# A change to a kernel

A Trainium2 kernel in Tile for eight cores. Each change is traced through the code before it is run; then its result is given, and at the end why.

## The inputs

From the reference program:

~~~python
D_MODEL = 1024
BATCH = 1
SEQ = 1024
DEPTH = 1
CHUNK = 64
N_MEM = 256
EPS = 1e-6
ROPE_THETA = 10000.0
NEG = -1e30
A_HEADS = 4
A_DK = 64
A_DV = 2 * A_DK
A_QK_W = A_HEADS * 2 * A_DK
A_WIDTH = A_HEADS * A_DV
Q_BLOCK = 128
B_HEADS = 8
B_DH = 64
B_WIDTH = B_HEADS * B_DH
B_LEFT_CHUNKS = 8
B_MAX_REL = 256
X_HEADS = 4
X_DH = D_MODEL // X_HEADS
D_FF = -(-(8 * D_MODEL) // (3 * 256)) * 256
OFF_QA = 0
OFF_KA = OFF_QA + A_QK_W
OFF_VA = OFF_KA + A_QK_W
OFF_QB = OFF_VA + A_WIDTH
OFF_KB = OFF_QB + B_WIDTH
OFF_VB = OFF_KB + B_WIDTH
OFF_GA = OFF_VB + B_WIDTH
OFF_GB = OFF_GA + D_MODEL
IN_COLS = OFF_GB + D_MODEL
kernel_name = "hybrid_diffattn_chunkband_memxattn_swiglu"
_drawn_inputs = setup_float32
def setup_float32(seed: int = 0) -> dict:
    key = jax.random.key(0)
    ks = jax.random.split(key, 24)
    nrm = lambda k, shape, sc: jax.random.normal(k, shape, jnp.float32) * sc
    gain = lambda k, shape: 1.0 + 0.05 * jax.random.normal(k, shape, jnp.float32)
    L = DEPTH
    return {
        "x": nrm(ks[0], (BATCH, SEQ, D_MODEL), 1.0),
        "mem": nrm(ks[1], (BATCH, N_MEM, D_MODEL), 1.0),
        "norm_mix_g": gain(ks[2], (L, D_MODEL)),
        "w_in": nrm(ks[3], (L, D_MODEL, IN_COLS), D_MODEL ** -0.5),
        "lam_q1": nrm(ks[4], (L, A_DK), 0.1),
        "lam_k1": nrm(ks[5], (L, A_DK), 0.1),
        "lam_q2": nrm(ks[6], (L, A_DK), 0.1),
        "lam_k2": nrm(ks[7], (L, A_DK), 0.1),
        "subln_g": gain(ks[8], (L, A_DV)),
        "rel_bias": nrm(ks[9], (L, B_HEADS, 2 * B_MAX_REL + 1), 0.1),
        "w_up_a": nrm(ks[10], (L, A_WIDTH, D_MODEL), A_WIDTH ** -0.5),
        "w_up_b": nrm(ks[11], (L, B_WIDTH, D_MODEL), B_WIDTH ** -0.5),
        "w_out": nrm(ks[12], (L, D_MODEL, D_MODEL), D_MODEL ** -0.5),
        "norm_cross_g": gain(ks[13], (L, D_MODEL)),
        "norm_mem_g": gain(ks[14], (L, D_MODEL)),
        "w_cq": nrm(ks[15], (L, D_MODEL, D_MODEL), D_MODEL ** -0.5),
        "w_ckv": nrm(ks[16], (L, D_MODEL, 2 * D_MODEL), D_MODEL ** -0.5),
        "w_co": nrm(ks[17], (L, D_MODEL, D_MODEL), D_MODEL ** -0.5),
        "norm_ffn_g": gain(ks[18], (L, D_MODEL)),
        "w_gate_up": nrm(ks[19], (L, D_MODEL, 2 * D_FF), D_MODEL ** -0.5),
        "w_down": nrm(ks[20], (L, D_FF, D_MODEL), D_FF ** -0.5),
        "norm_final_g": gain(ks[21], (D_MODEL,)),
    }
def setup_float32(seed=0):
    import zlib
    import numpy as np
    out = dict(_drawn_inputs(seed))
    spreads = {}
    factors = {'lam_k1': 4.019,
     'lam_q2': 4.261,
     'rel_bias': 8.0,
     'norm_cross_g': 8.0,
     'norm_mem_g': 7.287,
     'norm_ffn_g': 8.0}
    for name, (base, spread) in spreads.items():
        noise = np.random.default_rng([zlib.crc32(name.encode()), seed]).standard_normal(out[name].shape)
        drawn = base * np.exp(spread * noise) if base else spread * noise
        out[name] = __import__('jax').numpy.asarray(drawn.astype(out[name].dtype))
    for name, factor in factors.items():
        out[name] = (out[name] * factor).astype(out[name].dtype)
    return out
def setup_inputs():
    return {k: jnp.asarray(v).astype(jnp.bfloat16) for k, v in setup_float32(0).items()}
~~~

## The kernel

This version passes the check below.

~~~python
import numpy as np
import ml_dtypes
from concourse import mybir, bass
I32 = mybir.dt.int32
BF = mybir.dt.bfloat16
H = mybir.dt.float16
FR = mybir.dt.float32r
F32 = mybir.dt.float32
ACTF = mybir.ActivationFunctionType
ALU = mybir.AluOpType
AX = mybir.AxisListType
NEG = -1e30
EPS = 1e-6
LAM_INIT = 0.8 - 0.6
def input_shard_spec():
    return {"rel_bias": (None, ("core_a", "core_b", "hbm"), None)}
def _consts():
    eye = np.eye(128, dtype=np.float32)
    anti = eye[::-1].copy()
    mask = np.zeros((128, 128), np.float32)
    mask[:64, 64:] = NEG
    cm = np.concatenate([eye, anti, mask], axis=1).astype(ml_dtypes.bfloat16)
    inv = 1.0 / (10000.0 ** (np.arange(0, 64, 2, dtype=np.float32) / 64))
    ang = np.arange(1024, dtype=np.float32)[None, :] * inv[:, None]
    c, s = np.cos(ang), np.sin(ang)
    tab = np.stack([np.concatenate([c, c], 0), np.concatenate([s, -s], 0)], axis=1)
    return cm, np.ascontiguousarray(tab).astype(np.float16)
def kernel(tc, ins, outs):
    nc = tc.nc
    G8 = [list(range(8))]
    out = outs[0]
    x, mem, w_in = ins["x"], ins["mem"], ins["w_in"]
    cm_np, tab_np = _consts()
    cm_d = nc.inline_tensor(cm_np, name="cm_const")
    tab_d = nc.inline_tensor(tab_np, name="tab_const")
    def kp(w, n0=None, n1=None):
        a = w[0].rearrange("(k p) n -> p k n", p=128)
        return a if n0 is None else a[:, :, n0:n1]
    P = tc.tile_pool(name="P", bufs=1)
    pp = P.__enter__()
    PS = tc.tile_pool(name="PS", bufs=1, space=bass.MemoryType.PSUM)
    ps = PS.__enter__()
    def big():
        return ps.tile([128, 1024], F32, tag="big", bufs=2, name="big")
    def sm():
        return ps.tile([128, 512], F32, tag="sm", bufs=4, name="sm")
    def pst(dt):
        return ps.tile([128, 1024], dt, tag="sm", bufs=4, name="pst")
    def wtile(name, dt=BF):
        return pp.tile([128, 8, 1024], dt, tag="W", bufs=8, name=name)
    xall = wtile("xall")
    Win = wtile("Win")
    hT = wtile("hT")
    WinB, WinH = Win[:], Win[:].bitcast(H)
    W_qk, W_vv, W_kv = WinH[:, :, 0:256], WinH[:, :, 256:448], WinH[:, :, 704:960]
    W_ups, W_out, W_cq, W_co = (wtile(n) for n in ("W_ups", "W_out", "W_cq", "W_co"))
    CH = [(i * 512, min(512, 2816 - i * 512)) for i in range(6)]
    W_gu = {}
    Gr = pp.tile([128, 8, 256], H, name="Gr")
    yAr = pp.tile([128, 8, 128], H, name="yAr")
    yBr = pp.tile([128, 8, 64], H, name="yBr")
    KVr = pp.tile([128, 8, 512], H, name="KVr")
    rs_all = pp.tile([128, 8, 1], F32, name="rs_all")
    cm = pp.tile([128, 384], BF, name="cm")
    ident, anti, maskA = cm[:, 0:128], cm[:, 128:256], cm[:, 256:384]
    id16 = pp.tile([128, 128], H, name="id16")
    id2 = pp.tile([128, 128], BF, name="id2")
    idr = pp.tile([128, 128], FR, name="idr")
    id2r = pp.tile([128, 128], FR, name="id2r")
    ones = pp.tile([128, 128], H, name="ones")
    onec = pp.tile([128, 1], BF, name="onec")
    grow = pp.tile([32, 128], BF, name="grow")
    gf = pp.tile([128, 4, 8], F32, name="gf")
    gh = pp.tile([128, 8], F32, name="gh")
    xoT = pp.tile([128, 8, 128], BF, name="xoT")
    x1T = pp.tile([128, 8, 128], FR, name="x1T")
    subg = pp.tile([128, 1], BF, name="subg")
    subf = pp.tile([128, 1], F32, name="subf")
    gfin = pp.tile([128, 1024], BF, name="gfin")
    lamt = pp.tile([128, 4, 64], BF, name="lamt")
    lam = pp.tile([128, 8], F32, name="lam")
    EN = mybir.EngineType
    MS = tc.manual_schedule(engines={EN.PE, EN.Activation, EN.DVE, EN.SP, EN.Pool})
    MS.__enter__()
    col = tc.collective(replica_groups=G8, shared_outs=[rs_all[:], Gr[:], yAr[:], yBr[:], KVr[:]], sems=5)
    cc = col.__enter__()
    EP = tc.tile_pool(name="E", bufs=1)
    ep = EP.__enter__()
    tab = ep.tile([64, 2, 1024], H, name="tab")
    rb = ep.tile([128, 1024], H, name="rb")
    x_own = ep.tile([128, 1024], BF, tag="xo", name="x_own")
    rs_own = ep.tile([128, 1], F32, name="rs_own")
    e1 = ep.tile([1, 768], BF, name="e1")
    TB = ep.tile([128, 640], BF, name="TB")
    QA = ep.tile([128, 1024], H, name="QA")
    KA = ep.tile([128, 1024], H, name="KA")
    QB = ep.tile([128, 1024], H, name="QB")
    KB = ep.tile([128, 1024], H, name="KB")
    NMA = ep.tile([128, 8, 65], H, name="NMA")
    NMB = ep.tile([128, 8], H, name="NMB")
    VV = ep.tile([128, 8, 194], H, name="VV")
    yB_s = ep.tile([128, 8, 64], H, name="yB_s")
    mT = ep.tile([128, 8, 256], BF, tag="mg", name="mT")
    mraw = ep.tile([128, 2, 1024], BF, tag="mr", name="mraw")
    rbm = ep.tile([128, 256], H, name="rbm")
    DR = tc.tile_pool(name="DR", bufs=1, space=bass.MemoryType.DRAM)
    dr = DR.__enter__()
    extd = dr.tile([1, 768], BF, name="extd")
    gated = dr.tile([8, 16], H, name="gated")
    gate32 = dr.tile([1, 1], F32, name="gate32")
    nc.scalar.dma_start(out=cm[:], in_=cm_d[:, :])
    pid_a = nc.scalar.partition_id()
    nc.scalar.dma_start(out=x_own[:], in_=x[0, bass.ds(pid_a * 128, 128), :])
    for i, n in enumerate(["norm_mix_g", "norm_mem_g", "norm_cross_g", "norm_ffn_g"]):
        nc.gpsimd.dma_start(out=grow[i * 8:(i + 1) * 8, :], in_=ins[n][0].rearrange("(k p) -> k p", p=128))
    nc.gpsimd.dma_start(out=e1[:, 0:384], in_=ins["rel_bias"][0, :, 129:513])
    nc.gpsimd.dma_start(out=tab[:], in_=tab_d[:, :, :])
    for t in range(3):
        nc.sync.dma_start(out=xall[:, t, :], in_=x[0, t * 128:(t + 1) * 128, :])
    pid = nc.sync.partition_id()
    nc.sync.dma_start(out=xall[:, 3, :], in_=x[0, 384:512, :])
    wi = w_in[0].rearrange("(k p) n -> p k n", p=128)
    for i, off in enumerate([0, 1536, 512, 2048]):
        nc.sync.dma_start(out=WinB[:, :, i * 64:(i + 1) * 64], in_=wi[:, :, bass.ds(pid * 64 + off, 64)])
    def load_w(W, n):
        for a in (0, 2, 4, 6):
            nc.sync.dma_start(out=W[:, a:a + 2, :], in_=kp(ins[n])[:, a:a + 2, :])
    def load_gu(j):
        o, n = CH[j]
        W_gu[j] = wtile(f"W_gu{j}").rearrange("p k (u n) -> p k u n", u=2)
        for u in range(2):
            for a in (0, 4):
                nc.sync.dma_start(out=W_gu[j][:, a:a + 4, u, 0:n], in_=kp(ins["w_gate_up"], u * 2816 + o, u * 2816 + o + n)[:, a:a + 4])
    epst = pp.tile([128, 2], F32, name="epst")
    nc.vector.memset(ones[:], 1.0)
    nc.vector.memset(onec[:], 1.0)
    nc.vector.memset(epst[:, 0:1], EPS)
    nc.vector.memset(epst[:, 1:2], 4 * EPS)
    nc.vector.memset(QA[:], 0.0)
    nc.vector.memset(KA[:], 0.0)
    nc.vector.memset(QB[:], 0.0)
    nc.vector.memset(KB[:], 0.0)
    nc.gpsimd.memset(KA[64:65, :], 1.0)
    nc.gpsimd.memset(KB[0:1, :], 1.0)
    nc.vector.memset(NMA[:], 0.0)
    nc.vector.memset(VV[:, :, 0:1], 1.0)
    nc.vector.memset(VV[:, :, 193:194], 1.0)
    nc.vector.tensor_copy(id16[:], ident)
    pool = {"s": ep}
    def rsqrt_(y, m, eps, n=1):
        w = pool["s"].tile([128, 3, n], F32, tag="nw", bufs=3, name="nw")
        wi_ = w[:].bitcast(I32)
        nc.vector.tensor_scalar(w[:, 0], m, 256.0 * eps, None, ALU.add)
        nc.vector.tensor_scalar(wi_[:, 1], wi_[:, 0], 1, None, ALU.logical_shift_right)
        nc.vector.tensor_scalar(wi_[:, 1], wi_[:, 1], -1.0, float(0x5F3759DF), ALU.mult, ALU.add)
        for c in (3.0, 12.0):
            dst = w[:, 1] if c == 3.0 else y
            if n == 1:
                nc.vector.scalar_tensor_tensor(w[:, 2], w[:, 1], w[:, 0], w[:, 1], ALU.mult, ALU.mult)
            else:
                nc.vector.tensor_tensor(w[:, 2], w[:, 1], w[:, 1], ALU.mult)
                nc.vector.tensor_tensor(w[:, 2], w[:, 2], w[:, 0], ALU.mult)
            nc.vector.scalar_tensor_tensor(dst, w[:, 2], c, w[:, 1], ALU.subtract, ALU.mult)
    def transp(src, dst, ev):
        p = pst(BF)
        for k in range(8):
            nc.tensor.transpose(p[:, k * 128:(k + 1) * 128], src[:, k * 128:(k + 1) * 128], ident)
        pr = p[:].rearrange("p (k f) -> p k f", k=8)
        if ev == "both":
            nc.scalar.copy(dst[:, 0:3, :], pr[:, 0:3])
            nc.vector.tensor_copy(dst[:, 3:8, :], pr[:, 3:8])
        else:
            nc.scalar.copy(dst[:, :, :], pr)
    junk = ep.tile([128, 1024], BF, tag="junk", bufs=1, name="junk")
    ms0 = ep.tile([128, 8], F32, name="ms0")
    nc.scalar.activation(ms0[:, 7:8], epst[:, 1:2], ACTF.Sqrt)
    pqk = []
    dgs = ep.tile([128, 8, 128], H, tag="ys", name="dgs")
    def proj(half):
        hs = slice(half * 512, half * 512 + 512)
        p = big()
        pqk.append(p)
        for blk in range(2):
            for k in range(8):
                nc.tensor.matmul(p[:, blk * 512:(blk + 1) * 512], W_qk[:, k, blk * 128:(blk + 1) * 128], hT[:, k, hs], start=(k == 0), stop=(k == 7))
    for t in range(3):
        transp(xall[:, t, :], hT[:, :, t * 128:(t + 1) * 128], "both")
        if t == 2:
            pgf = sm()
            nc.tensor.matmul(pgf[:, 0:32], grow[:], ident[0:32, 0:32], start=True, stop=True)
            nc.vector.tensor_copy(gf[:].rearrange("p a k -> p (a k)"), pgf[:, 0:32])
            nc.vector.tensor_copy(e1[:, 384:768], e1[:, 383:384].to_broadcast([1, 384]))
            nc.vector.tensor_scalar(e1[:], e1[:], 8.0, None, ALU.mult)
    nc.scalar.activation(junk[:], x_own[:], ACTF.Square, scale=1.0 / 32, accum_out=ms0[:, 0:1])
    nc.scalar.activation(ms0[:, 1:2], ms0[:, 0:1], ACTF.Sqrt, bias=epst[:, 0:1])
    nc.vector.reciprocal(rs_own[:], ms0[:, 1:2])
    inc = cc.remote_dma_broadcast_einops(rs_all[:], rs_own[:], remote_sem=cc.sems[4], repeat="R p f -> S p R f")
    cc.wait_inc(cc.sems[4], inc, acquire=[rs_all[:]])
    nc.sync.dma_start(out=gate32[0:1, 0:1], in_=rs_own[0:1, :])
    for t in range(4, 8):
        nc.sync.dma_start(out=xall[:, t, :], in_=x[0, t * 128:(t + 1) * 128, :])
    nc.sync.dma_start(out=WinB[:, :, 256:384], in_=wi[:, :, bass.ds((pid // 2) * 128 + 1024, 128)])
    nc.sync.dma_start(out=WinB[:, :, 384:448], in_=wi[:, :, bass.ds(pid * 64 + 2560, 64)])
    nc.sync.dma_start(out=extd[:], in_=e1[:])
    wk = ins["w_ckv"][0].rearrange("(k p) n -> p k n", p=128)
    for t in range(2):
        nc.sync.dma_start(out=mraw[:, t, :], in_=mem[0, t * 128:(t + 1) * 128, :])
    ea = extd[:]
    nc.sync.dma_start(out=TB[:], in_=bass.AP(tensor=ea.tensor, offset=ea.offset, ap=[[1, 128], [1, 640]]))
    nc.sync.dma_start(out=WinB[:, :, 704:832], in_=wk[:, :, bass.ds(pid * 128, 128)])
    nc.sync.dma_start(out=WinB[:, :, 832:960], in_=wk[:, :, bass.ds(pid * 128 + 1024, 128)])
    nc.sync.dma_start(out=WinB[:, :, 448:576], in_=wi[:, :, bass.ds(pid * 128 + 3072, 128)])
    nc.sync.dma_start(out=WinB[:, :, 576:704], in_=wi[:, :, bass.ds(pid * 128 + 4096, 128)])
    for i, n in enumerate(["w_up_a", "w_up_b"]):
        for a in (0, 2):
            nc.sync.dma_start(out=W_ups[:, i * 4 + a:i * 4 + a + 2, :], in_=kp(ins[n])[:, a:a + 2, :])
    load_w(W_out, "w_out")
    load_w(W_cq, "w_cq")
    load_w(W_co, "w_co")
    transp(xall[:, 3, :], hT[:, :, 384:512], "both")
    for k in range(8):
        nc.vector.tensor_scalar(W_qk[:, k], WinB[:, k, 0:256], gf[:, 0, k:k + 1], None, ALU.mult)
    proj(0)
    for t in range(4, 6):
        transp(xall[:, t, :], hT[:, :, t * 128:(t + 1) * 128], "both")
    for t in range(8):
        nc.vector.tensor_scalar(dgs[:, t], id16[:], rs_all[:, t], None, ALU.mult)
    for t in range(6, 8):
        transp(xall[:, t, :], hT[:, :, t * 128:(t + 1) * 128], "both")
    load_gu(0)
    load_gu(1)
    for hh in range(2):
        p = sm()
        nc.tensor.matmul(p[:], ones[:], dgs[:, hh * 4:hh * 4 + 4, :], start=True, stop=True)
        nc.scalar.copy(rb[:, hh * 512:(hh + 1) * 512], p[:])
    proj(1)
    cosT, sinT = tab[:, 0], tab[:, 1]
    for half in range(2):
        hs = slice(half * 512, half * 512 + 512)
        rbb = rb[0:64, hs].unsqueeze(1).to_broadcast([64, 2, 512])
        nc.vector.tensor_tensor(tab[:, :, hs], tab[:, :, hs], rbb, ALU.mult)
        for blk, (A, B) in enumerate([(QA, QB), (KA, KB)]):
            p = pqk[half][:, blk * 512:(blk + 1) * 512]
            r1 = ep.tile([64, 512], H, tag="r1", bufs=1, name="r1")
            r2 = ep.tile([64, 512], H, tag="r2", bufs=1, name="r2")
            nc.scalar.copy(B[64:128, hs], p[64:128, :])
            nc.vector.tensor_tensor(r1[:], p[0:64, :], cosT[:, hs], ALU.mult)
            nc.vector.tensor_tensor(r2[0:32, :], p[32:64, :], sinT[32:64, hs], ALU.mult)
            nc.vector.tensor_tensor(r2[32:64, :], p[0:32, :], sinT[0:32, hs], ALU.mult)
            nc.gpsimd.tensor_tensor(A[0:64, hs], r1[:], r2[:], ALU.add)
        if half == 0:
            for k in range(8):
                nc.scalar.activation(W_vv[:, k], WinB[:, k, 256:448], ACTF.Copy, scale=gf[:, 0, k:k + 1])
    for B in (QB, KB):
        for half in range(2):
            hs = slice(half * 512, half * 512 + 512)
            nc.gpsimd.tensor_tensor(B[64:128, hs], B[64:128, hs], rb[64:128, hs], ALU.mult)
    nc.gpsimd.tensor_copy(idr[:], ident)
    nc.gpsimd.tensor_scalar(id2r[:], ident, 2.0, None, ALU.mult)
    nc.gpsimd.tensor_scalar(id2[:], ident, 2.0, None, ALU.mult)
    nc.gpsimd.tensor_scalar(gh[:], gf[:, 2, :], 0.5, None, ALU.mult)
    nc.gpsimd.dma_start(out=subg[:], in_=ins["subln_g"][0].rearrange("(p o) -> p o", o=1))
    for i, n in enumerate(["lam_q1", "lam_k1", "lam_q2", "lam_k2"]):
        nc.gpsimd.dma_start(out=lamt[:, i, :], in_=ins[n][0:1, :].to_broadcast([128, 64]))
    nc.gpsimd.dma_start(out=gfin[:], in_=ins["norm_final_g"].rearrange("(o d) -> o d", o=1).to_broadcast([128, 1024]))
    for k in range(8):
        nc.gpsimd.tensor_scalar(WinH[:, k, 448:704], WinB[:, k, 448:704], gf[:, 0, k:k + 1], None, ALU.mult)
    PTA = [ep.tile([128, 1024 - 128 * kt], H, name=f"PTA{kt}") for kt in range(8)]
    def pieces(lo, hi, step=512):
        c = lo
        while c < hi:
            n = min(hi, (c // step + 1) * step)
            yield c, n
            c = n
    def max_A(t):
        w = (t + 1) * 128
        p = big()
        for a, b in pieces(0, w):
            nc.tensor.matmul(p[:, a:b], QA[:, t * 128:(t + 1) * 128], KA[:, a:b], start=True, stop=(b != w))
        nc.tensor.matmul(p[:, w - 128:w], ident, maskA, start=False, stop=True)
        nc.vector.tensor_reduce(NMA[:, t, 64:65], p[:, 0:w], AX.X, ALU.max, negate=True)
    def max_B(t):
        k0 = max(0, t - 4)
        w = (t + 1 - k0) * 128
        p = big()
        for a, b in pieces(0, w):
            nc.tensor.matmul(p[:, a:b], QB[:, t * 128:(t + 1) * 128], KB[:, k0 * 128 + a:k0 * 128 + b], start=True, stop=False)
        for kt in range(k0, t + 1):
            d = t - kt
            o = (kt - k0) * 128
            nc.tensor.matmul(p[:, o:o + 128], TB[:, d * 128:(d + 1) * 128], anti, start=False, stop=(o + 128 == w or (o + 128) % 512 == 0))
        nc.vector.tensor_reduce(NMB[:, t:t + 1], p[:, 0:w], AX.X, ALU.max, negate=True)
    def v_proj(t):
        p = sm()
        for k in range(8):
            nc.tensor.matmul(p[:, 0:192], hT[:, k, t * 128:(t + 1) * 128], W_vv[:, k, :], start=(k == 0), stop=(k == 7))
        nc.scalar.activation(VV[:, t, 1:193], p[:, 0:192], ACTF.Copy, scale=rs_all[:, t])
    def aug_A(hq):
        p = sm()
        for i in range(4):
            t = hq * 4 + i
            nc.tensor.matmul(p[0:65, i * 128:(i + 1) * 128], NMA[:, t, :], ident, start=True, stop=True)
        nc.scalar.copy(QA[64:65, hq * 512:(hq + 1) * 512], p[64:65, :])
    def aug_B(hq):
        p = sm()
        for i in range(4):
            t = hq * 4 + i
            nc.tensor.matmul(p[0:1, i * 128:(i + 1) * 128], NMB[:, t:t + 1], ident, start=True, stop=True)
        nc.scalar.copy(QB[0:1, hq * 512:(hq + 1) * 512], p[0:1, :])
    yA_s = ep.tile([128, 8, 128], H, tag="ys", name="yA_s")
    rsm = ep.tile([128, 2], F32, name="rsm")
    dgm = ep.tile([128, 2, 128], H, name="dgm")
    def mem_stats():
        for t in range(2):
            nc.scalar.activation(junk[:], mraw[:, t, :], ACTF.Square, scale=1.0 / 32, accum_out=ms0[:, t + 2:t + 3])
        nc.scalar.activation(ms0[:, 4:6], ms0[:, 2:4], ACTF.Sqrt, bias=epst[:, 0:1])
        nc.vector.reciprocal(rsm[:], ms0[:, 4:6])
        for t in range(2):
            nc.vector.tensor_scalar(dgm[:, t], id16[:], rsm[:, t:t + 1], None, ALU.mult)
    def mem_T():
        for t in range(2):
            transp(mraw[:, t, :], mT[:, :, t * 128:(t + 1) * 128], "act")
        p = sm()
        nc.tensor.matmul(p[:, 0:256], ones[:], dgm[:], start=True, stop=True)
        nc.scalar.copy(rbm[:], p[:, 0:256])
    def mem_kv():
        KV_s = ep.tile([128, 512], H, tag="xo", name="KV_s")
        p = sm()
        for k in range(8):
            nc.tensor.matmul(p[:, 0:256], W_kv[:, k, 0:128], mT[:, k, :], start=(k == 0), stop=(k == 7))
        nc.vector.tensor_tensor(KV_s[:, 0:256], p[:, 0:256], rbm[:], ALU.mult)
        p = sm()
        for t in range(2):
            for k in range(8):
                nc.tensor.matmul(p[:, t * 128:(t + 1) * 128], mT[:, k, t * 128:(t + 1) * 128], W_kv[:, k, 128:256], start=(k == 0), stop=(k == 7))
            nc.scalar.activation(KV_s[:, 256 + t * 128:384 + t * 128], p[:, t * 128:(t + 1) * 128], ACTF.Copy, scale=rsm[:, t:t + 1])
        inc = cc.remote_dma_broadcast_einops(KVr[:], KV_s[:], remote_sem=cc.sems[3], repeat="R p f -> S p R f")
        cc.wait_inc(cc.sems[3], inc, acquire=[KVr[:]])
    for t in range(4):
        v_proj(t)
    mem_stats()
    for t in range(4):
        v_proj(4 + t)
        max_A(t)
    nc.vector.memset(TB[0:64, 0:64], NEG)
    nc.vector.memset(TB[64:128, 576:640], NEG)
    for k in range(8):
        nc.scalar.activation(WinH[:, k, 704:960], WinB[:, k, 704:960], ACTF.Copy, scale=gf[:, 1, k:k + 1])
    mem_T()
    transp(x_own, xoT, "act")
    nc.scalar.activation(ms0[:, 6:7], epst[:, 1:2], ACTF.Exp)
    for t in range(4, 8):
        max_A(t)
    aug_A(0)
    aug_A(1)
    PTB = []
    def PTB_tiles():
        lo = ep.tile([128, 3, 640], H, tag="mr", name="PTB_lo")
        PTB.extend(lo[:, kt, :] for kt in range(3))
        PTB.extend(ep.tile([128, 128 * (min(kt + 4, 7) - kt + 1)], H, name=f"PTB{kt}") for kt in range(3, 8))
        G.append(ep.tile([128, 8, 256], H, tag="mg", name="G_s"))
    G = []
    def st_A(kt):
        w = 1024 - kt * 128
        p = big()
        for a, b in pieces(0, w):
            nc.tensor.matmul(p[:, a:b], KA[:, kt * 128:(kt + 1) * 128], QA[:, kt * 128 + a:kt * 128 + b], start=True, stop=(a != 0))
        nc.tensor.matmul(p[:, 0:128], maskA, ident, start=False, stop=True)
        nc.scalar.activation(PTA[kt][:, :], p[:, 0:w], ACTF.Exp, scale=0.125)
    def st_B(kt):
        w = 128 * (min(kt + 4, 7) - kt + 1)
        p = big()
        for a, b in pieces(0, w):
            nc.tensor.matmul(p[:, a:b], KB[:, kt * 128:(kt + 1) * 128], QB[:, kt * 128 + a:kt * 128 + b], start=True, stop=False)
            nc.tensor.matmul(p[:, a:b], anti, TB[:, a:b], start=False, stop=True)
        nc.scalar.activation(PTB[kt][:, :], p[:, 0:w], ACTF.Exp, scale=0.125)
    def g_proj(ab, hh):
        hs = slice(hh * 512, hh * 512 + 512)
        p = sm()
        for k in range(8):
            nc.tensor.matmul(p[:], WinH[:, k, 448 + ab * 128:576 + ab * 128], hT[:, k, hs], start=(k == 0), stop=(k == 7))
        gt = ep.tile([128, 512], H, tag="gt", bufs=1, name="gt")
        nc.vector.tensor_tensor(gt[:], p[:], rb[:, hs], ALU.mult)
        nc.scalar.activation(G[0][:, hh * 4:hh * 4 + 4, ab * 128:(ab + 1) * 128], gt[:].rearrange("p (s f) -> p s f", s=4), ACTF.Tanh, scale=0.5)
    def pv_A(t):
        p = sm()
        for kt in range(t + 1):
            o = (t - kt) * 128
            nc.tensor.matmul(p[:, 0:129], PTA[kt][:, o:o + 128], VV[:, kt, 0:129], start=(kt == 0), stop=(kt == t))
        rs = ep.tile([128, 1], F32, tag="rs", bufs=4, name="rs")
        nc.vector.reciprocal(rs[:], p[:, 0:1])
        nc.vector.tensor_scalar(yA_s[:, t, :], p[:, 1:129], rs[:], None, ALU.mult)
    def pv_B(t):
        p = sm()
        k0 = max(0, t - 4)
        for kt in range(k0, t + 1):
            o = (t - kt) * 128
            nc.tensor.matmul(p[:, 0:65], PTB[kt][:, o:o + 128], VV[:, kt, 129:194], start=(kt == k0), stop=(kt == t))
        rs = ep.tile([128, 1], F32, tag="rs", bufs=4, name="rs")
        nc.vector.reciprocal(rs[:], p[:, 64:65])
        nc.vector.tensor_scalar(yB_s[:, t, :], p[:, 0:64], rs[:], None, ALU.mult)
    for kt in range(8):
        st_A(kt)
        max_B(kt)
        if kt == 2:
            mem_kv()
    aug_B(0)
    aug_B(1)
    PTB_tiles()
    for kt in range(8):
        st_B(kt)
        pv_A(kt)
    inc = cc.remote_dma_broadcast_einops(yAr[:], yA_s[:], remote_sem=cc.sems[1], rearrange="R p S f -> S p R f")
    cc.wait_inc(cc.sems[1], inc, acquire=[yAr[:]])
    for t in range(8):
        pv_B(t)
    inc = cc.remote_dma_broadcast_einops(yBr[:], yB_s[:], remote_sem=cc.sems[2], rearrange="R p S f -> S p R f")
    cc.wait_inc(cc.sems[2], inc, acquire=[yBr[:]])
    for hh in range(2):
        for ab in range(2):
            g_proj(ab, hh)
    inc = cc.remote_dma_broadcast_einops(Gr[:], G[0][:], remote_sem=cc.sems[0], rearrange="R p S f -> S p R f")
    cc.wait_inc(cc.sems[0], inc, acquire=[Gr[:]])
    nc.sync.dma_start(out=gated[:, :], in_=Gr[0:1, :, 0:16])
    load_gu(2)
    load_gu(3)
    DR.__exit__(None, None, None)
    EP.__exit__(None, None, None)
    col.__exit__(None, None, None)
    LP = tc.tile_pool(name="L", bufs=1, reuse_waits="tile")
    lp = LP.__enter__()
    pool["s"] = lp
    every = lp.tile([128, 8, 1024], BF, name="every")
    rs_ev = lp.tile([128, 8, 1], F32, name="rs_ev")
    W_dn = []
    wd = ins["w_down"][0].rearrange("(k p) n -> p k n", p=128)
    def load_dn():
        a = len(W_dn)
        b = min(a + 8, 22)
        w = wtile("W_dn")
        m = (a + b) // 2
        for c, d in ((a, m), (m, b)):
            nc.sync.dma_start(out=w[:, c - a:d - a, :], in_=wd[:, c:d, :])
        W_dn.extend(w[:, i, :] for i in range(b - a))
    l2 = lp.tile([128, 2, 64], F32, name="l2")
    nc.vector.tensor_tensor(l2[:, 0], lamt[:, 0], lamt[:, 1], ALU.mult)
    nc.vector.tensor_tensor(l2[:, 1], lamt[:, 2], lamt[:, 3], ALU.mult)
    nc.vector.tensor_reduce(lam[:, 0:2], l2[:], AX.X, ALU.add)
    nc.scalar.activation(lam[:, 2:4], lam[:, 0:2], ACTF.Exp)
    nc.vector.tensor_tensor(lam[:, 4:5], lam[:, 3:4], lam[:, 2:3], ALU.subtract)
    nc.vector.tensor_scalar(lam[:, 5:6], lam[:, 4:5], -LAM_INIT, None, ALU.add)
    nc.vector.tensor_scalar(subf[:], subg[:], 1.0 - LAM_INIT, None, ALU.mult)
    o32 = lp.tile([128, 4, 128], H, tag="s0", name="o32")
    osq = lp.tile([128, 4, 128], F32, tag="s1", name="osq")
    dgo = lp.tile([128, 4, 128], H, tag="s2", name="dgo")
    yT = lp.tile([128, 8, 128], H, tag="s3", name="yT")
    wtmp = lp.tile([128, 12], F32, name="wtmp")
    yv = yAr[:].rearrange("p (h c) f -> p h c f", c=2)
    nc.vector.scalar_tensor_tensor(o32[:], yv[:, :, 1], lam[:, 5:6], yv[:, :, 0], ALU.mult, ALU.add)
    nc.vector.tensor_tensor(osq[:], o32[:], o32[:], ALU.mult)
    nc.vector.tensor_reduce(wtmp[:, 0:4], osq[:], AX.X, ALU.add)
    nc.vector.tensor_scalar(wtmp[:, 4:8], wtmp[:, 0:4], 2.0, None, ALU.mult)
    rsqrt_(wtmp[:, 8:12], wtmp[:, 4:8], EPS, 4)
    for h in range(4):
        nc.vector.tensor_scalar(dgo[:, h], id16[:], wtmp[:, 8 + h:9 + h], None, ALU.mult)
    pt = sm()
    for h in range(4):
        nc.tensor.matmul(pt[:, h * 128:(h + 1) * 128], o32[:, h, :], dgo[:, h], start=True, stop=True)
    nc.scalar.activation(yT[:, 0:4, :], pt[:].rearrange("p (h f) -> p h f", h=4), ACTF.Copy, scale=subf[:])
    pt = pst(H)
    ybf = yBr[:].rearrange("p r f -> p (r f)")
    for h in range(4):
        nc.tensor.transpose(pt[:, h * 128:(h + 1) * 128], ybf[:, h * 128:(h + 1) * 128], id16[:])
    nc.vector.tensor_copy(yT[:, 4:8, :], pt[:, 0:512].rearrange("p (h f) -> p h f", h=4))
    def v3(ap, k=4):
        return ap.rearrange("p (k f) -> p k f", k=k)
    mgT = lp.tile([128, 8, 128], H, tag="s4", name="mgT")
    m1 = lp.tile([128, 8, 128], H, tag="s5", name="m1")
    m2 = lp.tile([128, 8, 128], H, tag="s6", name="m2")
    pu2 = big(), big()
    for s_ in range(2):
        p = pu2[s_]
        for c in range(8):
            for k in range(4):
                nc.tensor.matmul(p[:, c * 128:(c + 1) * 128], W_ups[:, s_ * 4 + k, c * 128:(c + 1) * 128], yT[:, s_ * 4 + k, :], start=(k == 0), stop=(k == 3))
            step = 4 if s_ == 0 else 2
            if c % step == step - 1:
                c0 = c + 1 - step
                mo = (m1, m2)[s_]
                nc.vector.scalar_tensor_tensor(mo[:, c0:c + 1], Gr[:, c0:c + 1, s_ * 128:(s_ + 1) * 128], 1.0, v3(p[:, c0 * 128:(c + 1) * 128], step), ALU.add, ALU.mult)
                if s_ == 1:
                    nc.vector.tensor_tensor(mgT[:, c0:c + 1], m1[:, c0:c + 1], m2[:, c0:c + 1], ALU.add)
    load_gu(4)
    st = lp.tile([128, 16], F32, name="st")
    def resid(idm, baseT, W, actT, hh, late=(6, 7)):
        p = sm()
        nc.tensor.matmul(p[:], idm, baseT[:, hh * 4:hh * 4 + 4, :], start=True, stop=False)
        ks = [k for k in range(8) if k not in late]
        for grp in (ks, list(late)):
            for c in range(4):
                for k in grp:
                    cc_ = hh * 4 + c
                    nc.tensor.matmul(p[:, c * 128:(c + 1) * 128], W[:, k, cc_ * 128:(cc_ + 1) * 128], actT[:, k, :], start=False, stop=(grp is not ks and c == 3 and k == late[-1]))
        return p
    def after(p, hh, gain, sqs, cps, xg, sq, xT):
        nc.vector.tensor_tensor(xg[:, hh * 4:hh * 4 + 4], v3(p[:]), gain[:, hh * 4:hh * 4 + 4].unsqueeze(2).to_broadcast([128, 4, 128]), ALU.mult)
        nc.scalar.activation(sq[:, hh * 4:hh * 4 + 4], v3(p[:]), ACTF.Square, scale=sqs)
        nc.scalar.activation(xT[:, hh * 4:hh * 4 + 4], v3(p[:]), ACTF.Copy, scale=cps)
    def stats(sq, y):
        p = sm()
        for k in range(8):
            nc.tensor.matmul(p[:, 0:1], sq[:, k, :], onec[:], start=(k == 0), stop=(k == 7))
        rsqrt_(y, p[:, 0:1], EPS)
    xg = lp.tile([128, 8, 128], H, tag="s7", name="xg")
    sq = lp.tile([128, 8, 128], BF, tag="s8", name="sq")
    for hh in range(2):
        p = resid(id2[:], xoT, W_out, mgT, hh)
        after(p, hh, gh, 0.25, 0.5, xg, sq, x1T)
    load_gu(5)
    qT = lp.tile([128, 8, 128], H, tag="s3", name="qT")
    sc = big()
    po = big()
    pc = lp.tile([128, 4, 256], H, tag="s0", name="pc")
    pT = lp.tile([128, 8, 128], H, tag="s1", name="pT")
    oT = lp.tile([128, 8, 128], H, tag="s5", name="oT")
    cmx = lp.tile([128, 20], F32, name="cmx")
    rc = st[:, 0:1]
    def cq_blocks(cs):
        tl = {c: sm() for c in cs}
        for grp in (range(0, 6), range(6, 8)):
            for c in cs:
                for k in grp:
                    nc.tensor.matmul(tl[c][:, 0:128], W_cq[:, k, c * 128:(c + 1) * 128], xg[:, k, :], start=(k == 0), stop=(k == 7))
        for c in cs:
            if c % 2:
                nc.scalar.copy(qT[:, c, :], tl[c][:, 0:128])
            else:
                nc.vector.tensor_copy(qT[:, c, :], tl[c][:, 0:128])
    def score(h):
        o = h * 256
        for c2 in range(2):
            nc.tensor.matmul(sc[:, o:o + 256], qT[:, h * 2 + c2, :], KVr[:, h * 2 + c2, 0:256], start=(c2 == 0), stop=(c2 == 1))
        nc.vector.tensor_reduce(cmx[:, h:h + 1], sc[:, o:o + 256], AX.X, ALU.max, negate=True)
        nc.vector.tensor_scalar(cmx[:, 4 + h:5 + h], cmx[:, h:h + 1], st[:, 1:2], None, ALU.mult)
        nc.scalar.activation(pc[:, h, :], sc[:, o:o + 256], ACTF.Exp, bias=cmx[:, 4 + h:5 + h], scale=st[:, 1:2], accum_out=cmx[:, 8 + h:9 + h])
        nc.vector.reciprocal(cmx[:, 12 + h:13 + h], cmx[:, 8 + h:9 + h])
        d = lp.tile([128, 128], H, tag="dgh", bufs=2, name="dgh")
        nc.vector.tensor_scalar(d[:], id16[:], cmx[:, 12 + h:13 + h], None, ALU.mult)
        return d
    def attend(h, d):
        pt = sm()
        for m in range(2):
            nc.tensor.matmul(pt[:, m * 128:(m + 1) * 128], pc[:, h, m * 128:(m + 1) * 128], d[:], start=True, stop=True)
        nc.scalar.copy(pT[:, h * 2:h * 2 + 2, :], v3(pt[:, 0:256], 2))
        for c2 in range(2):
            o = (h * 2 + c2) * 128
            for m in range(2):
                nc.tensor.matmul(po[:, o:o + 128], KVr[:, h * 2 + c2, 256 + m * 128:384 + m * 128], pT[:, h * 2 + m, :], start=(m == 0), stop=(m == 1))
        nc.vector.tensor_copy(oT[:, h * 2:h * 2 + 2, :], v3(po[:, h * 256:(h + 1) * 256], 2))
    cq_blocks([0, 1, 2])
    stats(sq, rc)
    nc.vector.tensor_scalar(st[:, 1:2], rc, 1.0 / 16, None, ALU.mult)
    cq_blocks([3])
    d0 = score(0)
    cq_blocks([4, 5])
    d1 = score(1)
    attend(0, d0)
    cq_blocks([6, 7])
    d2 = score(2)
    attend(1, d1)
    d3 = score(3)
    attend(2, d2)
    attend(3, d3)
    load_dn()
    x2T = lp.tile([128, 8, 128], FR, name="x2T")
    xf = lp.tile([128, 8, 128], H, tag="s4", name="xf")
    sq2 = lp.tile([128, 8, 128], BF, tag="s8", name="sq2")
    for hh in range(2):
        p = resid(idr[:], x1T, W_co, oT, hh)
        after(p, hh, gf[:, 3], 0.5, 1.0, xf, sq2, x2T)
    load_dn()
    aT = lp.tile([128, 22, 128], BF, name="aT")
    rbf = lp.tile([128, 128], F32, name="rbf")
    dgf = lp.tile([128, 128], H, name="dgf")
    for j in range(6):
        o, n = CH[j]
        nb = n // 128
        pgu = sm(), sm()
        for u, p in enumerate(pgu):
            for cb in range(nb):
                for k in range(8):
                    nc.tensor.matmul(p[:, cb * 128:(cb + 1) * 128], W_gu[j][:, k, u, cb * 128:(cb + 1) * 128], xf[:, k, :], start=(k == 0), stop=(k == 7))
            if j == 0 and u == 0:
                stats(sq2, st[:, 2:3])
                nc.vector.tensor_scalar(dgf[:], id16[:], st[:, 2:3], None, ALU.mult)
                pb_ = sm()
                nc.tensor.matmul(pb_[:, 0:128], ones[:], dgf[:], start=True, stop=True)
                nc.scalar.copy(rbf[:], pb_[:, 0:128])
        pg, pu = (v3(p[:, 0:n], nb) for p in pgu)
        if j == 0:
            load_dn()
        rbb = rbf[:].unsqueeze(1).to_broadcast([128, nb, 128])
        gs = lp.tile([128, 4, 128], H, tag="gs", bufs=2, name="gs")
        ur = lp.tile([128, 4, 128], BF, tag="ur", bufs=2, name="ur")
        th = lp.tile([128, 4, 128], H, tag="th", bufs=2, name="th")
        sg = lp.tile([128, 4, 128], BF, tag="sg", bufs=2, name="sg")
        nc.vector.tensor_tensor(gs[:, 0:nb], pg, rbb, ALU.mult)
        nc.scalar.activation(th[:, 0:nb], gs[:, 0:nb], ACTF.Tanh, scale=0.5)
        nc.vector.tensor_tensor(ur[:, 0:nb], pu, rbb, ALU.mult)
        nc.vector.scalar_tensor_tensor(sg[:, 0:nb], th[:, 0:nb], 1.0, gs[:, 0:nb], ALU.add, ALU.mult)
        nc.vector.tensor_tensor(aT[:, j * 4:j * 4 + nb], sg[:, 0:nb], ur[:, 0:nb], ALU.mult)
    nc.scalar.activation(st[:, 8:9], epst[:, 1:2], ACTF.Sqrt)
    p3 = big()
    ms3 = lp.tile([128, 4], F32, name="ms3")
    jk = lp.tile([128, 512], BF, tag="s3", name="jk")
    for hh in range(2):
        cs = slice(hh * 512, hh * 512 + 512)
        for k in range(22):
            nc.tensor.matmul(p3[:, cs], aT[:, k, :], W_dn[k][:, cs], start=(k == 0), stop=(k == 21))
            if k == 8:
                for c in range(4):
                    cb = hh * 4 + c
                    nc.tensor.matmul(p3[:, cb * 128:(cb + 1) * 128], x2T[:, cb, :], id2r[:], start=False, stop=False)
        nc.scalar.activation(jk[:], p3[:, cs], ACTF.Square, scale=1.0 / 64, accum_out=ms3[:, hh:hh + 1])
    nc.vector.tensor_tensor(ms3[:, 2:3], ms3[:, 0:1], ms3[:, 1:2], ALU.add)
    nc.scalar.activation(ms3[:, 3:4], ms3[:, 2:3], ACTF.Sqrt, scale=4.0, bias=epst[:, 1:2])
    nc.vector.reciprocal(ms3[:, 3:4], ms3[:, 3:4])
    yo = lp.tile([128, 1024], BF, tag="s5", name="yo")
    nc.vector.scalar_tensor_tensor(yo[:], p3[:], ms3[:, 3:4], gfin[:], ALU.mult, ALU.mult)
    with tc.collective(replica_groups=G8, shared_outs=[every[:]], sems=1) as c2:
        inc = c2.remote_dma_broadcast_einops(every[:], yo[:], remote_sem=c2.sems[0], repeat="R p f -> S p R f")
        c2.wait_inc(c2.sems[0], inc, acquire=[every[:]])
    nc.sync.dma_start(out=out[0].rearrange("(r p) f -> p r f", r=8), in_=every[:])
    MS.__exit__(None, None, None)
    LP.__exit__(None, None, None)
    PS.__exit__(None, None, None)
    P.__exit__(None, None, None)
~~~

## The check

Each version is built for the chip and then run in the instruction-level simulator with its race detector on. The run must end, and the outputs must be finite and agree with the reference within bounds. A version can fail by a data race, a semaphore race, a deadlock, NaN or inf, wrong values, a read of memory that it has not written, or a refusal by the build. The simulator fills memory that was never written with NaN and refuses most reads of bytes that still belong to an earlier tile. Tile gives a tile its slot at its first write; tiles of one tag take their slots in the order in which the code first writes them, while other ready work may be reordered; a deadlock over slots is found when the kernel is built.

## Change 1, to the kernel above

~~~diff
--- before.py
+++ after.py
@@ -41,16 +41,16 @@
     PS = tc.tile_pool(name="PS", bufs=1, space=bass.MemoryType.PSUM)
     ps = PS.__enter__()
     def big():
-        return ps.tile([128, 1024], F32, tag="big", bufs=2, name="big")
+        return ps.tile([128, 1024], F32, tag="big", bufs=3, name="big")
     def sm():
-        return ps.tile([128, 512], F32, tag="sm", bufs=4, name="sm")
+        return ps.tile([128, 512], F32, tag="sm", bufs=2, name="sm")
     def pst(dt):
-        return ps.tile([128, 1024], dt, tag="sm", bufs=4, name="pst")
+        return ps.tile([128, 1024], dt, tag="sm", bufs=2, name="pst")
     def wtile(name, dt=BF):
         return pp.tile([128, 8, 1024], dt, tag="W", bufs=8, name=name)
     xall = wtile("xall")
+    hT = wtile("hT")
     Win = wtile("Win")
-    hT = wtile("hT")
     WinB, WinH = Win[:], Win[:].bitcast(H)
     W_qk, W_vv, W_kv = WinH[:, :, 0:256], WinH[:, :, 256:448], WinH[:, :, 704:960]
     W_ups, W_out, W_cq, W_co = (wtile(n) for n in ("W_ups", "W_out", "W_cq", "W_co"))
@@ -100,8 +100,8 @@
     NMB = ep.tile([128, 8], H, name="NMB")
     VV = ep.tile([128, 8, 194], H, name="VV")
     yB_s = ep.tile([128, 8, 64], H, name="yB_s")
-    mT = ep.tile([128, 8, 256], BF, tag="mg", name="mT")
-    mraw = ep.tile([128, 2, 1024], BF, tag="mr", name="mraw")
+    mT = ep.tile([128, 8, 256], BF, name="mT")
+    mraw = ep.tile([128, 2, 1024], BF, name="mraw")
     rbm = ep.tile([128, 256], H, name="rbm")
     DR = tc.tile_pool(name="DR", bufs=1, space=bass.MemoryType.DRAM)
     dr = DR.__enter__()
@@ -183,6 +183,11 @@
         for blk in range(2):
             for k in range(8):
                 nc.tensor.matmul(p[:, blk * 512:(blk + 1) * 512], W_qk[:, k, blk * 128:(blk + 1) * 128], hT[:, k, hs], start=(k == 0), stop=(k == 7))
+    def warm(n):
+        p = sm()
+        for _ in range(n):
+            nc.tensor.matmul(p[:], QA[:, 0:128], QA[:, 0:512], start=True, stop=True)
+    warm(6)
     for t in range(3):
         transp(xall[:, t, :], hT[:, :, t * 128:(t + 1) * 128], "both")
         if t == 2:
@@ -216,23 +221,21 @@
             nc.sync.dma_start(out=W_ups[:, i * 4 + a:i * 4 + a + 2, :], in_=kp(ins[n])[:, a:a + 2, :])
     load_w(W_out, "w_out")
     load_w(W_cq, "w_cq")
-    load_w(W_co, "w_co")
+    nc.sync.dma_start(out=W_co[:, 0:2, :], in_=kp(ins["w_co"])[:, 0:2, :])
+    nc.sync.dma_start(out=W_co[:, 2:4, :], in_=kp(ins["w_co"])[:, 2:4, :])
     transp(xall[:, 3, :], hT[:, :, 384:512], "both")
     for k in range(8):
         nc.vector.tensor_scalar(W_qk[:, k], WinB[:, k, 0:256], gf[:, 0, k:k + 1], None, ALU.mult)
+    warm(5)
     proj(0)
-    for t in range(4, 6):
-        transp(xall[:, t, :], hT[:, :, t * 128:(t + 1) * 128], "both")
     for t in range(8):
         nc.vector.tensor_scalar(dgs[:, t], id16[:], rs_all[:, t], None, ALU.mult)
-    for t in range(6, 8):
-        transp(xall[:, t, :], hT[:, :, t * 128:(t + 1) * 128], "both")
-    load_gu(0)
-    load_gu(1)
     for hh in range(2):
         p = sm()
         nc.tensor.matmul(p[:], ones[:], dgs[:, hh * 4:hh * 4 + 4, :], start=True, stop=True)
         nc.scalar.copy(rb[:, hh * 512:(hh + 1) * 512], p[:])
+    for t in range(4, 8):
+        transp(xall[:, t, :], hT[:, :, t * 128:(t + 1) * 128], "both")
     proj(1)
     cosT, sinT = tab[:, 0], tab[:, 1]
     for half in range(2):
@@ -264,7 +267,7 @@
         nc.gpsimd.dma_start(out=lamt[:, i, :], in_=ins[n][0:1, :].to_broadcast([128, 64]))
     nc.gpsimd.dma_start(out=gfin[:], in_=ins["norm_final_g"].rearrange("(o d) -> o d", o=1).to_broadcast([128, 1024]))
     for k in range(8):
-        nc.gpsimd.tensor_scalar(WinH[:, k, 448:704], WinB[:, k, 448:704], gf[:, 0, k:k + 1], None, ALU.mult)
+        nc.gpsimd.tensor_scalar(WinH[:, k, 704:960], WinB[:, k, 704:960], gf[:, 1, k:k + 1], None, ALU.mult)
     PTA = [ep.tile([128, 1024 - 128 * kt], H, name=f"PTA{kt}") for kt in range(8)]
     def pieces(lo, hi, step=512):
         c = lo
@@ -338,27 +341,25 @@
         cc.wait_inc(cc.sems[3], inc, acquire=[KVr[:]])
     for t in range(4):
         v_proj(t)
+    for t in range(4):
+        max_A(t)
+        v_proj(4 + t)
+    for k in range(8):
+        nc.scalar.activation(WinH[:, k, 448:704], WinB[:, k, 448:704], ACTF.Copy, scale=gf[:, 0, k:k + 1])
     mem_stats()
-    for t in range(4):
-        v_proj(4 + t)
-        max_A(t)
+    aug_A(0)
     nc.vector.memset(TB[0:64, 0:64], NEG)
     nc.vector.memset(TB[64:128, 576:640], NEG)
-    for k in range(8):
-        nc.scalar.activation(WinH[:, k, 704:960], WinB[:, k, 704:960], ACTF.Copy, scale=gf[:, 1, k:k + 1])
-    mem_T()
-    transp(x_own, xoT, "act")
     nc.scalar.activation(ms0[:, 6:7], epst[:, 1:2], ACTF.Exp)
     for t in range(4, 8):
         max_A(t)
-    aug_A(0)
     aug_A(1)
     PTB = []
     def PTB_tiles():
-        lo = ep.tile([128, 3, 640], H, tag="mr", name="PTB_lo")
+        lo = ep.tile([128, 3, 640], H, name="PTB_lo")
         PTB.extend(lo[:, kt, :] for kt in range(3))
         PTB.extend(ep.tile([128, 128 * (min(kt + 4, 7) - kt + 1)], H, name=f"PTB{kt}") for kt in range(3, 8))
-        G.append(ep.tile([128, 8, 256], H, tag="mg", name="G_s"))
+        G.append(ep.tile([128, 8, 256], H, name="G_s"))
     G = []
     def st_A(kt):
         w = 1024 - kt * 128
@@ -399,14 +400,26 @@
         rs = ep.tile([128, 1], F32, tag="rs", bufs=4, name="rs")
         nc.vector.reciprocal(rs[:], p[:, 64:65])
         nc.vector.tensor_scalar(yB_s[:, t, :], p[:, 0:64], rs[:], None, ALU.mult)
+    l2 = ep.tile([128, 2, 64], F32, name="l2")
+    nc.vector.tensor_tensor(l2[:, 0], lamt[:, 0], lamt[:, 1], ALU.mult)
+    nc.vector.tensor_tensor(l2[:, 1], lamt[:, 2], lamt[:, 3], ALU.mult)
+    nc.vector.tensor_reduce(lam[:, 0:2], l2[:], AX.X, ALU.add)
+    nc.scalar.activation(lam[:, 2:4], lam[:, 0:2], ACTF.Exp)
+    nc.vector.tensor_tensor(lam[:, 4:5], lam[:, 3:4], lam[:, 2:3], ALU.subtract)
+    nc.vector.tensor_scalar(lam[:, 5:6], lam[:, 4:5], -LAM_INIT, None, ALU.add)
+    nc.vector.tensor_scalar(subf[:], subg[:], 1.0 - LAM_INIT, None, ALU.mult)
+    PTB_tiles()
+    g_proj(0, 0)
     for kt in range(8):
         st_A(kt)
         max_B(kt)
-        if kt == 2:
-            mem_kv()
-    aug_B(0)
+        if kt in (2, 4, 6):
+            g_proj(*((1, 0), (0, 1), (1, 1))[kt // 2 - 1])
+        if kt == 3:
+            aug_B(0)
     aug_B(1)
-    PTB_tiles()
+    inc = cc.remote_dma_broadcast_einops(Gr[:], G[0][:], remote_sem=cc.sems[0], rearrange="R p S f -> S p R f")
+    cc.wait_inc(cc.sems[0], inc, acquire=[Gr[:]])
     for kt in range(8):
         st_B(kt)
         pv_A(kt)
@@ -416,13 +429,15 @@
         pv_B(t)
     inc = cc.remote_dma_broadcast_einops(yBr[:], yB_s[:], remote_sem=cc.sems[2], rearrange="R p S f -> S p R f")
     cc.wait_inc(cc.sems[2], inc, acquire=[yBr[:]])
-    for hh in range(2):
-        for ab in range(2):
-            g_proj(ab, hh)
-    inc = cc.remote_dma_broadcast_einops(Gr[:], G[0][:], remote_sem=cc.sems[0], rearrange="R p S f -> S p R f")
-    cc.wait_inc(cc.sems[0], inc, acquire=[Gr[:]])
-    nc.sync.dma_start(out=gated[:, :], in_=Gr[0:1, :, 0:16])
+    nc.sync.dma_start(out=gated[0:1, :], in_=yBr[0:1, 0, 0:16])
+    for a in (4, 6):
+        nc.sync.dma_start(out=W_co[:, a:a + 2, :], in_=kp(ins["w_co"])[:, a:a + 2, :])
+    load_gu(0)
+    load_gu(1)
     load_gu(2)
+    transp(x_own, xoT, "act")
+    mem_T()
+    mem_kv()
     load_gu(3)
     DR.__exit__(None, None, None)
     EP.__exit__(None, None, None)
@@ -442,14 +457,6 @@
         for c, d in ((a, m), (m, b)):
             nc.sync.dma_start(out=w[:, c - a:d - a, :], in_=wd[:, c:d, :])
         W_dn.extend(w[:, i, :] for i in range(b - a))
-    l2 = lp.tile([128, 2, 64], F32, name="l2")
-    nc.vector.tensor_tensor(l2[:, 0], lamt[:, 0], lamt[:, 1], ALU.mult)
-    nc.vector.tensor_tensor(l2[:, 1], lamt[:, 2], lamt[:, 3], ALU.mult)
-    nc.vector.tensor_reduce(lam[:, 0:2], l2[:], AX.X, ALU.add)
-    nc.scalar.activation(lam[:, 2:4], lam[:, 0:2], ACTF.Exp)
-    nc.vector.tensor_tensor(lam[:, 4:5], lam[:, 3:4], lam[:, 2:3], ALU.subtract)
-    nc.vector.tensor_scalar(lam[:, 5:6], lam[:, 4:5], -LAM_INIT, None, ALU.add)
-    nc.vector.tensor_scalar(subf[:], subg[:], 1.0 - LAM_INIT, None, ALU.mult)
     o32 = lp.tile([128, 4, 128], H, tag="s0", name="o32")
     osq = lp.tile([128, 4, 128], F32, tag="s1", name="osq")
     dgo = lp.tile([128, 4, 128], H, tag="s2", name="dgo")
@@ -519,23 +526,22 @@
     load_gu(5)
     qT = lp.tile([128, 8, 128], H, tag="s3", name="qT")
     sc = big()
-    po = big()
     pc = lp.tile([128, 4, 256], H, tag="s0", name="pc")
     pT = lp.tile([128, 8, 128], H, tag="s1", name="pT")
     oT = lp.tile([128, 8, 128], H, tag="s5", name="oT")
     cmx = lp.tile([128, 20], F32, name="cmx")
     rc = st[:, 0:1]
-    def cq_blocks(cs):
-        tl = {c: sm() for c in cs}
+    def cq_pair(c):
+        p = big()
         for grp in (range(0, 6), range(6, 8)):
-            for c in cs:
+            for i in range(2):
                 for k in grp:
-                    nc.tensor.matmul(tl[c][:, 0:128], W_cq[:, k, c * 128:(c + 1) * 128], xg[:, k, :], start=(k == 0), stop=(k == 7))
-        for c in cs:
-            if c % 2:
-                nc.scalar.copy(qT[:, c, :], tl[c][:, 0:128])
-            else:
-                nc.vector.tensor_copy(qT[:, c, :], tl[c][:, 0:128])
+                    nc.tensor.matmul(p[:, i * 512:i * 512 + 128], W_cq[:, k, (c + i) * 128:(c + i + 1) * 128], xg[:, k, :], start=(k == 0), stop=(k == 7))
+        src = p[:].rearrange("p (i f) -> p i f", i=2)[:, :, 0:128]
+        if c % 4:
+            nc.scalar.copy(qT[:, c:c + 2, :], src)
+        else:
+            nc.vector.tensor_copy(qT[:, c:c + 2, :], src)
     def score(h):
         o = h * 256
         for c2 in range(2):
@@ -553,19 +559,19 @@
             nc.tensor.matmul(pt[:, m * 128:(m + 1) * 128], pc[:, h, m * 128:(m + 1) * 128], d[:], start=True, stop=True)
         nc.scalar.copy(pT[:, h * 2:h * 2 + 2, :], v3(pt[:, 0:256], 2))
         for c2 in range(2):
-            o = (h * 2 + c2) * 128
+            o = 256 + c2 * 128
             for m in range(2):
-                nc.tensor.matmul(po[:, o:o + 128], KVr[:, h * 2 + c2, 256 + m * 128:384 + m * 128], pT[:, h * 2 + m, :], start=(m == 0), stop=(m == 1))
-        nc.vector.tensor_copy(oT[:, h * 2:h * 2 + 2, :], v3(po[:, h * 256:(h + 1) * 256], 2))
-    cq_blocks([0, 1, 2])
+                nc.tensor.matmul(pt[:, o:o + 128], KVr[:, h * 2 + c2, 256 + m * 128:384 + m * 128], pT[:, h * 2 + m, :], start=(m == 0), stop=(m == 1))
+        nc.vector.tensor_copy(oT[:, h * 2:h * 2 + 2, :], v3(pt[:, 256:512], 2))
+    cq_pair(0)
     stats(sq, rc)
     nc.vector.tensor_scalar(st[:, 1:2], rc, 1.0 / 16, None, ALU.mult)
-    cq_blocks([3])
+    cq_pair(2)
     d0 = score(0)
-    cq_blocks([4, 5])
+    cq_pair(4)
     d1 = score(1)
     attend(0, d0)
-    cq_blocks([6, 7])
+    cq_pair(6)
     d2 = score(2)
     attend(1, d1)
     d3 = score(3)
@@ -585,7 +591,8 @@
     for j in range(6):
         o, n = CH[j]
         nb = n // 128
-        pgu = sm(), sm()
+        pgu = big()
+        pgu = pgu[:, 0:512], pgu[:, 512:1024]
         for u, p in enumerate(pgu):
             for cb in range(nb):
                 for k in range(8):
~~~

### Trace

1. Hunks, in order.
- PSUM tags: `big` 2 to 3 slots, `sm`/`pst` 4 to 2. The `hT` and `Win` tile() calls are swapped.
- `mT`, `mraw` lose tags `mg`, `mr`.
- New `warm(n)`: matmuls on `QA` into an `sm` tile, called with 6 and 5.
- Only half of `W_co` is loaded early; `load_gu(0)`, `load_gu(1)` are removed there; `dgs`/`rb` come before transposes 4 to 7.
- Pool now scales columns 704:960 by `gf[:, 1]`; ScalarE scales 448:704 by `gf[:, 0]`.
- `mem_stats`, `aug_A(0)` move; `mem_T` and the `x_own` transpose go late.
- `PTB_lo`, `G_s` lose their tags.
- `l2`/`lam` work enters pool E; `g_proj` and `aug_B(0)` enter the `st_A` loop; the `Gr` broadcast is earlier.
- `gated` reads `yBr`; the rest of `W_co`, `load_gu(0..2)`, `mem_T`, `mem_kv`, `load_gu(3)` follow.
- `l2` leaves L; `cq_blocks` becomes `cq_pair` on `big`; `po` becomes `pt[:, 256:512]`; `pgu` becomes one `big`.

2. PSUM space. `big` is 1024 fp32 = 4096 B, times 3 = 12288 B. `sm` is 2048 B, times 2 = 4096 B. The sum is 16384 B, exactly the 16 KiB per partition. It fits.

3. Can two `sm` slots jam? `transp` holds one until its copies; `resid` holds one until `after`; `stats` and `pb_` run while `pgu` sits in `big`; `attend` holds one `pt`. No place needs three live tiles. For `big`: `pqk` holds two until rope; later `sc` holds one and `cq_pair` rotates through the other two; `pu2` needs two. In the FFN three `pgu` tiles rotate after `sc` is dead. No cycle.

4. Does `warm` read unwritten bytes? `nc.vector.memset(QA[:], 0.0)` precedes both calls in the code, and the rope writes to `QA` come after. Output [128,512] fp32 is one bank, operands are fp16 in SBUF. Its result is unread. Closed by the memset.

5. W slots, eight. First writes: `xall`, `Win`, `hT`, `W_ups`, `W_out`, `W_cq`, `W_co`, then gu0 as the eighth. gu1 takes a released slot: `xall`, last read by transpose 7. gu2 needs another: `hT` is last read by `g_proj(1, 1)`, in the `kt == 6` trip, so it is released by then. `Win` is still read by `mem_kv` through `W_kv`, after `load_gu(2)`. Could gu2 be bound to `Win` and hang? Even then the SP queue would wait for PE matmuls whose inputs (`mT`, scaled `W_kv`) come from DMAs issued earlier; no printed consumer before them needs gu2. gu3 follows `mem_kv`. No cycle is visible.

6. In-place scales. 448:704 is loaded by SP, scaled once on ScalarE, then read by `g_proj(0, 0)`. 704:960 is loaded by SP, scaled once on Pool, read by `mem_kv`. Gains are index 0 (mix) and 1 (mem), as the columns require. The Pool operands lie in SBUF, and the passing version already ran the same `tensor_scalar` with `ALU.mult` on Pool, so the engine is legal.

7. Order of the max rows. `aug_B(0)` at `kt == 3` follows `max_B(3)`, so `NMB[:, 0:4]` are written. It writes `QB[0:1, 0:512]`; `max_B(4)` reads QB columns 512:640. `aug_A(0)` follows `max_A(0..3)`, and `max_A(4)` reads columns 512:640. `TB` memsets precede `max_B(0)`. Values hold.

8. `x_own` to `KV_s` (tag `xo`): the transpose of `x_own` precedes `mem_kv`, whose first write waits for release. `dgm`, `rsm` come from `mem_stats`, earlier. `lamt` and `subg` are filled by Pool DMAs issued before the moved `lam` block. `gated[0:1, :]` is [1,16] against `yBr[0:1, 0, 0:16]`, after its acquire. All written.

9. `attend`: columns 0:256 are copied to `pT` before the next matmul needs `pT`; a later `start=True` clears bits but not data (Trainium skill, PSUM page). `cq_pair` keeps its two interleaved groups at columns 0 and 512, which are different banks, so neither clears the other's bits.

10. SBUF space: four tiles that shared two tags now stand alone, and `l2` is added. The growth is 3840 + 4096 + 512 = 8448 B, so the total is formed.
Pool P: W 8 × 16384 = 131072; `Gr` 4096, `yAr` 2048, `yBr` 1024, `KVr` 8192, giving 146432. Then `rs_all` 32, `cm` 768, `id16` 256, `id2` 256, `idr` 512, `id2r` 512, `ones` 256, `onec` 32, `grow` 256, `gf` 128, `gh` 32, `xoT` 2048, `x1T` 4096, `subg` 32, `subf` 32, `gfin` 2048, `lamt` 512, `lam` 32, `epst` 32 (small ones rounded to 32). P = 158304.

11. Pool E: `tab` 4096, `rb` 2048, `xo` 2048, `rs_own` 32, `e1` 1536, `TB` 1280, `QA/KA/QB/KB` 8192, `NMA` 1056, `NMB` 32, `VV` 3104, `yB_s` 1024: 24448. `mT` 4096, `mraw` 4096, `rbm` 512, `junk` 2048, `ms0` 32, `ys` 2048, `r1`+`r2` 2048: 39328. `PTA` 4608 × 2 = 9216, `rsm` 32, `dgm` 512: 49088. `PTB_lo` 3840, `PTB3..7` 1920 × 2 = 3840, `G_s` 4096, `gt` 1024, `rs` 128, `l2` 512: E = 62528.

12. P + E = 220832 B. The Trainium skill's SBUF page gives 224 KiB active less 16 KiB of descriptor scratch, about 208 KiB = 212992 B. The excess is 7840 B. The old sum is 220832 − 8448 = 212384 B, 608 B under that limit, which agrees with the old version building. Could L's exit help? L opens only after `EP.__exit__`, so nothing of P or E is freed while E is open.

13. Weighing: the dataflow, slots and banks close on the printed lines. The space does not: P and E are open together and exceed the usable partition on every schedule, before anything runs. The remaining doubt is whether the builder really withholds the whole scratch. The forecast is a refusal for lack of SBUF space.

Verdict before the run: the build refuses it (chance of passing: 20 in 100).

### Result

The version was refused by the build.

~~~text
ValueError: Not enough space for pool "E" with 61.0625 kb per partition, max_allocated=0 in MemoryType.SB. There was 53.25 kb per partition left
Pool allocated at kernel.py:104
~~~

## Trying a fix

Steps 10 to 12 found this. Pool E, opened at line 104, needs step 11's 62528 B, the message's 61.0625 kb; 53.25 kb, 54528 B, is left. A repair must recover 8000 B: `G_s` reuses `tab`, `mT` reuses `PTB_lo`, `l2` reuses `r1`, all at their new places.

~~~diff
--- before.py
+++ after.py
@@ -87,5 +87,5 @@
     EP = tc.tile_pool(name="E", bufs=1)
     ep = EP.__enter__()
-    tab = ep.tile([64, 2, 1024], H, name="tab")
+    tab = ep.tile([64, 2, 1024], H, tag="mg", name="tab")
     rb = ep.tile([128, 1024], H, name="rb")
     x_own = ep.tile([128, 1024], BF, tag="xo", name="x_own")
@@ -101,5 +101,5 @@
     VV = ep.tile([128, 8, 194], H, name="VV")
     yB_s = ep.tile([128, 8, 64], H, name="yB_s")
-    mT = ep.tile([128, 8, 256], BF, name="mT")
+    mT = ep.tile([128, 8, 256], BF, tag="mr", name="mT")
     mraw = ep.tile([128, 2, 1024], BF, name="mraw")
     rbm = ep.tile([128, 256], H, name="rbm")
@@ -357,8 +357,8 @@
     PTB = []
     def PTB_tiles():
-        lo = ep.tile([128, 3, 640], H, name="PTB_lo")
+        lo = ep.tile([128, 3, 640], H, tag="mr", name="PTB_lo")
         PTB.extend(lo[:, kt, :] for kt in range(3))
         PTB.extend(ep.tile([128, 128 * (min(kt + 4, 7) - kt + 1)], H, name=f"PTB{kt}") for kt in range(3, 8))
-        G.append(ep.tile([128, 8, 256], H, name="G_s"))
+        G.append(ep.tile([128, 8, 256], H, tag="mg", name="G_s"))
     G = []
     def st_A(kt):
@@ -401,5 +401,5 @@
         nc.vector.reciprocal(rs[:], p[:, 64:65])
         nc.vector.tensor_scalar(yB_s[:, t, :], p[:, 0:64], rs[:], None, ALU.mult)
-    l2 = ep.tile([128, 2, 64], F32, name="l2")
+    l2 = ep.tile([128, 2, 64], F32, tag="r1", bufs=1, name="l2")
     nc.vector.tensor_tensor(l2[:, 0], lamt[:, 0], lamt[:, 1], ALU.mult)
     nc.vector.tensor_tensor(l2[:, 1], lamt[:, 2], lamt[:, 3], ALU.mult)
~~~

The tags save 4096 + 3840 + 512 = 8448 B, so E becomes 54080 B, 448 B under the space left. Rope ends before `g_proj(0, 0)` and `l2`; every `pv_B` precedes `mem_T`, so each later first write waits only on earlier work. The risk is a second fault hidden by the refusal, chiefly the weight slot of `load_gu(2)` before `mem_kv` or the tighter PSUM rotation. Neither shows a cycle on the printed lines. Chance of passing: 82 in 100.

The patched version passed the check.

The pass confirms that `E` fits once the three slots are shared, and no second fault showed; the patched version was not run on a chip. The patch cures the fault for the check and keeps every move of the change. It gives up some freedom: `G_s` waits for `tab`'s readers, `mT` for `PTB_lo`'s, `l2` for `r1`'s. One tag for `tab`, `G_s` and `mT` would also save 8192 B, untested.

## Why change 1 failed

The rule comes from the message: a pool must fit the bytes left per partition while `P` stays open. Before the change tags `mg` and `mr` protected these lines. `mT` shared a slot with `G_s`, and `mraw` with `PTB_lo`, each pair taking one slot of the larger size, 4096 B, and `l2` lay in `L`, which opens after `E` has closed.

On a chip. The build refuses this version, so no program exists and nothing reaches a chip.

On a chip. The build refuses this version, so no program exists and nothing reaches a chip.

The trace in hindsight. The forecast was right. Steps 10 to 12 decided it: the growth of 8448 B and E = 62528 both recount. Step 12 is false in two figures. "The excess is 7840 B" should be 8000 B, and "608 B under that limit" should be 448 B. Both come from setting the listed tiles against 212992 B: those of `P` do add to 158304 B, but the space left for `E` is 54528 B, which puts the sum at 212832 B, 160 B lower. Nothing printed names those 160 B, or says whether `P` holds them or the limit is lower. The refusal settles step 13's doubt about the scratch. It could not test steps 3 and 5 on deadlock; the patched version keeps their lines, and its pass bears out that there is no cycle over PSUM or `W` slots.

To carry over. When a change drops a shared tag or moves a tile into another pool, add up the slots of every tag in the pools open together, padded to 32 B, and compare the sum with the usable partition of about 208 KiB; where the old version had under 1 KiB spare, even a 4096 B tile decides it.
